# A change to a kernel

A Trainium2 kernel in raw Bass. Each change is traced through the code before it is run; then its result is given, and at the end why.

## The inputs

From the reference program:

~~~python
D_MODEL = 2048
BATCH = 1
SEQ = 256
DEPTH = 1
GRID_W = 64
MIX_WIDTH = D_MODEL
CONV_WIDTH = MIX_WIDTH // 2
NA_HEADS = 16
NA_HEAD_DIM = (MIX_WIDTH - CONV_WIDTH) // NA_HEADS
NA_WIDTH = NA_HEADS * NA_HEAD_DIM
CONV_KERNEL = 31
WIN_ROWS_MAX = 8
WIN_COLS = 16
D_FF = 4 * D_MODEL
IN_COLS = 2 * CONV_WIDTH + 3 * NA_WIDTH
RMS_EPS = 1e-6
LN_EPS = 1e-5
NEG_INF = -1e30
MLA_HEADS = 16
Q_LORA = 512
KV_LORA = 512
QK_NOPE = 128
QK_ROPE = 64
V_HEAD = 128
QK_HEAD = QK_NOPE + QK_ROPE
ROPE_THETA = 10000.0
Q_BLOCK = 128
SGU_WIDTH = D_MODEL
SGU_GROUPS = 8
SGU_GROUP_DIM = SGU_WIDTH // SGU_GROUPS
CHUNK = 128
PEER_HEADS = 8
N_KEYS = 128
N_EXPERTS = N_KEYS * N_KEYS
PEER_TOPK = 16
KEY_DIM = 128
TOKEN_BLOCK = 128
EPS = 1e-6
OFF_CQ = Q_LORA
OFF_CKV = OFF_CQ + KV_LORA
OFF_KPE = OFF_CKV + QK_ROPE
OFF_SGU = OFF_KPE + 2 * SGU_WIDTH
IN_COLS_2 = OFF_SGU + 2 * D_MODEL
_drawn_inputs = setup_inputs
def setup_inputs(seed=0):
    out = dict(first_inputs(seed))
    for name, value in second_inputs(seed + 1).items():
        if name != "x":
            out[name + "_2"] = value
    return out
def setup_inputs(seed=0):
    import zlib
    import numpy as np
    out = dict(_drawn_inputs(seed))
    spreads = {}
    factors = {'b_dw': 3.148,
     'conv_ln_b': 4.581,
     'rpb': 6.706,
     'g_norm1_2': 2.685,
     'g_q_a_2': 8.0,
     'g_kv_a_2': 5.564,
     'sgu_ln_g_2': 5.312,
     'sgu_ln_b_2': 26.381,
     'b_spatial_2': 3.853,
     'b_gate_2': 22.818,
     'g_norm2_2': 8.0}
    for name, (base, spread) in spreads.items():
        noise = np.random.default_rng([zlib.crc32(name.encode()), seed]).standard_normal(out[name].shape)
        drawn = base * np.exp(spread * noise) if base else spread * noise
        out[name] = __import__('jax').numpy.asarray(drawn.astype(out[name].dtype))
    for name, factor in factors.items():
        out[name] = (out[name] * factor).astype(out[name].dtype)
    return out
~~~

## The kernel

This version passes the check below. Parts that the changes do not touch are left out, as marked.

~~~python
from contextlib import ExitStack
import concourse.bass as bass
import numpy as np
from concourse import mybir
F32 = mybir.dt.float32
F32R = mybir.dt.float32r
I32 = mybir.dt.int32
U32 = mybir.dt.uint32
ACT = mybir.ActivationFunctionType
ALU = mybir.AluOpType
AX = mybir.AxisListType
P = 128
T = 256
NH = T // P
D = 2048
DC = D // P
CW = D // 2
CC = CW // P
TAPS = 31
PADT = T + TAPS - 1
HEADS, HD = 16, 64
GRID_W, WR, WC = 64, 8, 16
ROWS = T // GRID_W
FF = 4 * D
QUARTERS = FF // D
LORA, NOPE, ROPE, VH = 512, 128, 64, 128
QK = NOPE + ROPE
LC = LORA // P
GROUPS, GD = 8, 256
PH, NKEYS, TOPK = 8, 128, 16
PICKS = PH * TOPK
RING = 4
KPE_W = 256
GR = 8
NEG = -1e30
C_ID, C_NA, C_CAUSAL, C_TRIL, C_FREQ, C_IOTA = 0, 128, 384, 512, 640, 672
C_KEPT = 688
C_ALL = 800
VECS = [("pre_mix_g", DC), ("pre_mlp_g", DC), ("g_norm1_2", DC), ("g_norm2_2", DC), ("conv_ln_g", CC),
        ("conv_ln_b", CC), ("b_dw", CC), ("g_q_a_2", LC), ("g_kv_a_2", LC), ("b_spatial_2", GROUPS)]
VEC_AT = {}
_at = 0
for _name, _n in VECS:
    VEC_AT[_name] = _at
    _at += _n
VEC_ROWS = _at
# ... lines 47 to 52 left out
    window = np.where((key >= start) & (key < start + WC), 0.0, NEG)
# ... lines 54 to 56 left out
    half = ROPE // 2
# ... lines 58 to 72 left out
class Core:
    def __init__(self, nc, ctx):
        self.nc, self.stage = nc, 0
        self.past = []
        self.tiles = 0
        self.outs = 0
        self.ahead = 0
        self.paired = 0
        def sem(name):
            return ctx.enter_context(nc.semaphore(name))
        self.at = (nc.sbuf_base + 31) // 32 * 32
        sb = self.place
        self.const = sb("const", [P, C_KEPT])
        self.vec = sb("vec", [P, VEC_ROWS])
        self.small = sb("small", [P, 64])
        self.ring = sb("ring", [P, RING, 4, 512])
        self.wh = sb("wh", [P, 2, 4, 512], F32R)
        self.wl = sb("wl", [P, 2, 4, 512], F32R)
        self.x = sb("x", [P, NH, D])
        self.th = sb("th", [P, DC, T], F32R)
        self.tl = sb("tl", [P, DC, T], F32R)
        self.ps = ctx.enter_context(nc.psum_tensor("ps", [P, 8, 512], F32))
        self.landed = [sem(f"slab_landed{i}") for i in range(RING)]
        self.high_ready = sem("high_ready")
        self.low_ready = sem("low_ready")
        self.slabs_used = sem("slabs_used")
        self.outs_free = sem("outs_free")
        self.factor = self.small[:, 40:42]
        self.ident = self.const[:, C_ID:C_ID + P]
        self.arena = self.at
    def place(self, name, shape, dt=F32, at=None):
        at = self.at if at is None else self.arena + at
        size = 4 * int(np.prod(shape[1:]))
        self.at = at + (size + 31) // 32 * 32
        return self.nc.alloc_sbuf_tensor_at(name, shape, dt, offset=at)
    def scratch(self, at, *buffers):
        self.at = self.arena + at
        return [self.place(f"{b[0]}_{self.stage}", *b[1:]) for b in buffers]
    def v(self, name, chunk=0, n=1):
        return self.vec[:, VEC_AT[name] + chunk:VEC_AT[name] + chunk + n]
    def new(self, *names):
        self.stage += 1
        sems = [self.nc.alloc_semaphore(f"{n}_{self.stage}") for n in names]
        self.past += sems
        return sems
# ... lines 118 to 121 left out
            def _(pool):
                first = 0
                for n in range(1, len(ids) + 1):
                    if n == len(ids) or ids[n] != ids[n - 1] + 1:
                        pool.sem_clear(range(ids[first], ids[n - 1] + 1))
                        first = n
# ... lines 128 to 130 left out
    def load_slab(self, sp, dma, tile, i, first=False):
        if not first:
            sp.wait_ge(self.low_ready, (tile - 1) * (2 * RING) + (2 * i + 2))
        src = dma(i)
        if isinstance(src, tuple):
            for n in range(2):
                sp.dma_start(self.ring[:, i, :, n * T:(n + 1) * T], src[n]).then_inc(self.landed[i], 16)
            return
        sp.dma_start(self.ring[:, i, :, 0:src.shape[-1]], src).then_inc(self.landed[i], 16)
    def split_high(self, act, tile, i, w=512):
        act.wait_ge(self.landed[i], tile * 16 + (self.paired * 16 + 16))
        act.wait_ge(self.slabs_used, tile * RING + (i + 1))
        for two in (slice(0, 2), slice(2, 4)):
            self.nc.scalar.copy(self.wh[:, i % 2, two, 0:w], self.ring[:, i, two, 0:w]).then_inc(self.high_ready, 1)
    def split_low(self, dve, tile, i, w=512):
        for part, two in enumerate((slice(0, 2), slice(2, 4))):
            dve.wait_ge(self.high_ready, tile * (2 * RING) + (2 * i + part + 1))
            self.nc.vector.tensor_tensor(self.wl[:, i % 2, two, 0:w], self.ring[:, i, two, 0:w],
                                         self.wh[:, i % 2, two, 0:w].bitcast(F32), ALU.subtract).then_inc(self.low_ready, 1)
    def multiply_slab(self, pe, tile, i, out, th, tl, chunk, start, stop, w=512):
        mm = self.nc.tensor.matmul
# ... lines 152 to 163 left out
def tile_view(w, col, width=512):
    rows = w.rearrange("(s c p) n -> s p c n", c=4, p=P)
    def slab(i):
        return rows[i, :, :, bass.ds(col, width)]
    return slab
# ... lines 169 to 180 left out
def dense(core, name, n, source, evacuate, nexts, w=512, dve_slab=None, before=None,
          act_tile=None, dve_tile=None, act_slab=None, pool_part=None, after_slab=None, pe_slab=None, block=None, p0=0):
    nc, base, outs = core.nc, core.tiles, core.outs
    split = core.ahead
    core.ahead = 1 if nexts is not None else 0
# ... lines 186 to 192 left out
        block = block or local.enter_context(nc.Block())
# ... lines 194 to 263 left out
            def _(pool):
                pool_part(pool)
# ... lines 266 to 289 left out
def transpose_split(core, src, chunks, hi, lo, sems, scale=None):
    nc = core.nc
    turned, high, low = sems
    def psum(c):
        return core.ps[:, 4 + c % 4, 0:T]
    def pe_part(pe, first=0, end=chunks):
        for c in range(first, end):
            if c >= 4:
                pe.wait_ge(low, c - 3)
            for half in range(NH):
                last = nc.tensor.transpose(psum(c)[:, half * P:(half + 1) * P],
                                           src[:, half, c * P:(c + 1) * P], core.ident)
            last.then_inc(turned, 1)
    def act_part(act, first=0, end=chunks):
        for c in range(first, end):
            act.wait_ge(turned, c + 1)
            kw = {} if scale is None else {"scale": scale(c)}
            nc.scalar.activation(hi[:, c, :], psum(c), ACT.Copy, **kw).then_inc(high, 1)
    def dve_part(dve):
        for c in range(chunks):
            dve.wait_ge(high, c + 1)
            h = hi[:, c, :].bitcast(F32)
            if scale is None:
                nc.vector.tensor_tensor(lo[:, c, :], psum(c), h, ALU.subtract).then_inc(low, 1)
            else:
                nc.vector.scalar_tensor_tensor(out=lo[:, c, :], in0=psum(c), scalar=scale(c), in1=h,
                                               op0=ALU.mult, op1=ALU.subtract).then_inc(low, 1)
    return pe_part, act_part, dve_part
def rms_factor(nc, dve, step, ms, out, tmp, width, eps, mean_ready, rooted, k):
    nc.vector.tensor_scalar(ms, ms, 1.0 / width, eps, ALU.mult, ALU.add).then_inc(mean_ready, 1)
    dve.wait_ge(rooted, k)
    step(nc.vector.reciprocal(out, tmp))
    step(nc.vector.tensor_tensor(tmp, out, out, ALU.mult))
    step(nc.vector.tensor_tensor(tmp, tmp, ms, ALU.mult))
    step(nc.vector.tensor_scalar(tmp, tmp, -0.5, 1.5, ALU.mult, ALU.add))
    step(nc.vector.tensor_tensor(out, out, tmp, ALU.mult))
def newton_root(nc, step, ms, out, tmp):
    step(nc.vector.reciprocal(out, tmp))
    step(nc.vector.tensor_tensor(tmp, out, out, ALU.mult))
# ... lines 329 to 368 stand in the diff
    ms, rf, tmp, parts, parts_x = (core.small[:, a:b] for a, b in ((0, 2), (2, 4), (4, 6), (16, 24), (24, 32)))
    steps, mean_ready, rooted, x_ready, x_turned, x_high, x_low, x_sums = core.new(
        "dve_steps", "mean_ready", "rooted", "x_ready", "x_turned", "x_high", "x_low", "x_sums")
    parity = 0
    def bank(c):
        return core.ps[:, 4 + c % 4, 0:T]
# ... lines 375 to 380 left out
        def _(sp):
            for i in range(RING):
                core.load_slab(sp, nexts, base + 1, i)
    @block.tensor
    def _(pe):
        def turn(c):
            if c % 4 == 0:
                pe.wait_ge(x_ready, c // 2 + 2)
            if c >= 4:
                pe.wait_ge(x_low, c - 3)
            for half in range(NH):
                last = nc.tensor.transpose(bank(c)[:, half * P:(half + 1) * P], x[:, half, c * P:(c + 1) * P], core.ident)
            last.then_inc(x_turned, 1)
# ... lines 394 to 447 left out
    def _(dve):
        step = Steps(dve, steps)
# ... lines 450 to 457 left out
        def low(q):
# ... lines 459 to 463 left out
        for when in gained_when:
            dve.wait_ge(*when)
        mean(parts)
        dve.wait_ge(rooted, 1)
# ... lines 468 to 475 left out
        dve.wait_ge(x_sums, 2 * 4)
        mean(parts_x)
        dve.wait_ge(rooted, 2)
# ... lines 479 to 528 stand in the diff
        core.local = local
        pe_part, act_part, dve_part = transpose_split(core, src, chunks, hi, lo,
                                                      core.new("turned", "high", "low"), scale)
        block = local.enter_context(nc.Block())
# ... lines 533 to 535 left out
def mlp_stage(core, block, w_up, w_down, gain_row, gains, total, gained, nexts, scratch, junk):
    nc, base, outs = core.nc, core.tiles - 1, core.outs - 1
    parts = core.small[:, 16:24]
# ... lines 539 to 541 left out
    done, core.ahead, LAST = RING + core.ahead, 1, QUARTERS - 1
# ... lines 543 to 546 left out
    with ExitStack() as local:
        core.local = local
        cleared, squared, turned, f_high, f_low, gains_in, added, summed, scaled = core.new(
# ... lines 550 to 570 left out
            def turn(q, n):
                pe.wait_ge(squared, q * (2 * NT) + 2 * n + 2)
                pe.wait_ge(f_low, q * (2 * NT) + 2 * n + 2)
                for half in range(NH):
                    for j in range(4):
                        last = nc.tensor.transpose(core.ps[:, 4 + half, j * P:(j + 1) * P],
                                                   square[:, n % 2, half, j * P:(j + 1) * P], core.ident)
                    last.then_inc(turned, 1)
# ... lines 579 to 631 left out
        def _(pool):
            nc.gpsimd.memset(total[:], 0.0).then_inc(cleared, 1)
            with pool.Fori(0, QUARTERS) as q:
                for n in range(NT):
                    pool.wait_ge(core.outs_free, (q * (2 * NT) + (outs + n)) * 2 + 6)
                    for half in range(NH):
                        r = relu[:, n % 2, half, :]
                        nc.gpsimd.tensor_tensor(square[:, n % 2, half, :], r, r, ALU.mult).then_inc(squared, 1)
# ... lines 640 to 689 left out
def load_biases(sp, rpb, bias, biases_in, n):
    row, k = n // ROWS, n % ROWS
    half, r = row // (P // GRID_W), row % (P // GRID_W)
    src = bass.AP(rpb.tensor, (WR - 1 + k - row) * (2 * WC - 1) + WC - GRID_W,
# ... lines 694 to 708 left out
def mixing_source(w_in, w_out, s):
    t, r = mixing_slab(s)
    if t < PAIR_TILES:
        at = (0 if t < 4 else 2 * CW) + t % 4 * T
        return tile_view(w_in, at, T)(r), tile_view(w_in, at + CW, T)(r)
# ... lines 714 to 725 stand in the diff
        "conv_low", "stat_steps")
    (qk_turned, qk_laid, scored, masked, peaked, exps, inverted, evened, probs_turned, probs_laid, mixed, a_high, a_low) = core.new(
        "qk_turned", "qk_laid", "scored", "masked", "peaks_ready", "exps_ready", "inverted", "probs_even", "probs_turned",
        "probs_laid", "mixed", "attended_high", "attended_low")
    gains_in, summed, scaled = core.new("gain_rows_in", "squares_summed", "branch_scaled")
    biases_in = (upper_biases_in, lower_biases_in)
    parts = core.small[:, 16:24]
# ... lines 733 to 741 left out
    def bank(t, half):
        return core.ps[:, 2 * (t % 2) + half, :]
    def chunks(z, g):
        return z[:, 4 * g:4 * g + 4, :]
    def mix_bank(g):
# ... lines 747 to 752 stand in the diff
    @block.sync
    def _(sp):
# ... lines 755 to 760 stand in the diff
            if s < 2 * RING:
                some_biases(ROWS + 2 * (s - RING), 2)
            elif s < 3 * RING:
                some_biases(2 * ROWS + s - RING, 1)
            if s == IN_SLABS + RING:
                sp.wait_ge(silu, 2)
                sp.dma_start(b.gains[:], gain_row.partition_broadcast(P)).then_inc(gains_in, 16)
        for i in range(RING):
            core.load_slab(sp, nexts, base + MIX_TILES, i)
    @block.gpsimd
    def _(pool):
# ... lines 772 to 789 stand in the diff
            for c in range(2):
                for half in range(NH):
                    last = turn(core.ps[:, 4, c * T + half * P:c * T + (half + 1) * P],
                                b.raw[:, t % 2, half, T + c * P:T + (c + 1) * P], core.ident)
            last.then_inc(gated_turned, 1)
# ... lines 795 to 813 stand in the diff
            pe.wait_ge(probs_laid, h)
            for k in range(NH):
# ... lines 816 to 819 left out
        def weigh_values(g):
            pe.wait_ge(*evacuated(8 + g // 2))
            pe.wait_ge(probs_laid, 4 * g + 4)
# ... lines 823 to 829 stand in the diff
                pe.wait_ge(var_in, 1)
            for h in range(4 * g, 4 * g + 4):
                at, c = h % 2 * HD, h // 2 % 2
# ... lines 833 to 836 left out
        def sum_conv(p):
            pe.wait_ge(ones_in, 1)
            pe.wait_ge(taps, 2 * TAPS * (p + 1))
# ... lines 840 to 843 left out
        def sum_squares():
            for c in range(CC):
# ... lines 846 to 855 stand in the diff
            if s in (5, 9, 13, 17):
                turn_gated(s // RING - 1)
            if 23 <= s < 23 + HEADS:
# ... lines 859 to 866 left out
                sum_squares()
            if 38 <= s < 42:
# ... lines 869 to 876 stand in the diff
                    if t >= 2:
                        act.wait_ge(gated_turned, t - 1)
                    nc.scalar.activation(b.raw[:, t % 2, half, T:], bank(t, half)[:, T:], ACT.Sigmoid,
                                         scale=f).then_inc(gates_ready, 1)
                elif t < 8:
                    if t < 6:
                        act.wait_ge(gated_turned, t - 1)
                    else:
                        act.wait_ge(qk_turned, 2 * (t - 5))
                    nc.scalar.activation(b.raw[:, t % 2, half, :], bank(t, half), ACT.Copy, scale=f).then_inc(core.outs_free, 1)
                else:
                    nc.scalar.activation(b.v[:, half, (t - 8) * 512:(t - 7) * 512], bank(t, half), ACT.Copy,
                                         scale=f).then_inc(core.outs_free, 1)
        def lay_gated(t):
            act.wait_ge(gated_turned, t + 1)
            nc.scalar.copy(b.ut[:, 2 * t:2 * t + 2, side:side + T],
# ... lines 893 to 899 stand in the diff
        def exponents(h):
            act.wait_ge(peaked, h + 1)
            for half in range(NH):
                nc.scalar.activation(b.s[:, h % 2, half, :], b.s[:, h % 2, half, :], ACT.Exp,
                                     bias=b.peak[:, h % 2, half:half + 1],
                                     accum_out=b.total[:, h, half:half + 1]).then_inc(exps, 1)
        def squares_of_conv():
            for g in range(2):
                act.wait_ge(centred, g + 1)
                nc.scalar.activation(chunks(b.sq, g), chunks(b.xc, g), ACT.Square).then_inc(squared, 1)
        def sigmoids():
            for c in range(CC):
                act.wait_ge(normed, c // 4 + 1)
                nc.scalar.activation(b.raw_sq[:, c, :], b.xc[:, c, :], ACT.Sigmoid, scale=core.v("conv_ln_g", c),
                                     bias=core.v("conv_ln_b", c)).then_inc(sig, 1)
# ... lines 915 to 917 left out
        def attended_high(g):
            act.wait_ge(mixed, g + 1)
            nc.scalar.copy(core.th[:, CC + 2 * g:CC + 2 * g + 2, :], mix_bank(g)).then_inc(a_high, 1)
# ... lines 921 to 925 left out
        def sums(t):
            act.wait_ge(*used(t))
            if t > IN_TILES:
                act.wait_ge(core.outs_free, (t + outs) * 2 + 4)
            square(t, 1).then_inc(summed, 1)
            act.wait_ge(scaled, t - IN_TILES + 1)
# ... lines 932 to 939 stand in the diff
                lay_gated(s // RING - 1)
            if 22 <= s < 38 and s % RING in (2, 3):
# ... lines 942 to 946 left out
            if s == laid_at[-1] + 4:
                act.wait_ge(var_in, 1)
                nc.scalar.activation(ROOT, VAR, ACT.Sqrt).then_inc(rooted, 1)
# ... lines 950 to 962 left out
        nc.scalar.activation(core.small[:, 60:61], core.ident[:, 0:1], ACT.Sqrt)
        sums(MIX_TILES - 1)
# ... lines 965 to 970 stand in the diff
                o = b.raw[:, t % 2, half, T:]
                nc.vector.scalar_tensor_tensor(out=o, in0=bank(t, half)[:, 0:T], scalar=core.factor[:, half:half + 1], in1=o,
                                               op0=ALU.mult, op1=ALU.mult).then_inc(core.outs_free, 1)
        def some_taps(n0, n1):
            for n in range(n0, n1):
                c, k = work[n]
                if k == 0:
                    dve.wait_ge(pads, 2)
                    dve.wait_ge(gated_laid, c // 2 + 1)
                else:
                    dve.wait_ge(taps, n - 1)
# ... lines 982 to 986 left out
                                                          op0=ALU.mult, op1=ALU.add)
                ins_.then_inc(taps, 1)
# ... lines 989 to 995 stand in the diff
            o = b.s[:, h % 2].rearrange("p a (r k) -> p (a r) k", k=GRID_W)
            i = core.ps[:, 5, :].rearrange("p (r k) -> p r k", k=GRID_W)
            nc.vector.scalar_tensor_tensor(out=o, in0=i, scalar=scale, in1=m, op0=ALU.mult, op1=ALU.add).then_inc(masked, 1)
            dve.wait_ge(masked, h + 1)
            nc.vector.tensor_reduce(b.peak[:, h % 2, :], b.s[:, h % 2], AX.X, ALU.max, negate=True).then_inc(peaked, 1)
# ... lines 1001 to 1036 left out
        def conv_low(g):
            dve.wait_ge(c_high, g + 1)
            tt(chunks(core.tl, g), chunks(b.conv, g), chunks(core.th, g).bitcast(F32), ALU.subtract).then_inc(c_low, 1)
        def attended_low(g):
            dve.wait_ge(a_high, g + 1)
            c = slice(CC + 2 * g, CC + 2 * g + 2)
            tt(core.tl[:, c, :], mix_bank(g), core.th[:, c, :].bitcast(F32), ALU.subtract).then_inc(a_low, 1)
        def branch_scale(t):
            if t == IN_TILES:
                dve.wait_ge(gains_in, 16)
            dve.wait_ge(*used(t))
            tt(b.mix[:, 0, cols(t)], bank(t, 0), b.gains[:, cols(t)], ALU.mult).then_inc(scaled, 1)
# ... lines 1049 to 1056 stand in the diff
                variance()
            if 24 <= s < 24 + HEADS:
# ... lines 1059 to 1102 left out
    outs = core.outs
# ... lines 1104 to 1107 left out
    squares, = core.scratch(junk, ("junk", [P, 4, LORA]))
# ... lines 1109 to 1111 left out
    ms, rf, tmp = core.small[:, 0:4], core.small[:, 4:8], core.small[:, 8:12]
    freq = core.const[:, C_FREQ:C_FREQ + 32]
    def bank(c):
        return core.ps[:, 4 + c % 4, 0:T]
# ... lines 1116 to 1139 left out
    def by_vector(dve, slab, step=[]):
        if not step:
            step.append(Steps(dve, done))
        step = step[0]
# ... lines 1144 to 1206 left out
    nc, base, outs = core.nc, core.tiles, core.outs
    split, core.ahead = core.ahead, 1
# ... lines 1209 to 1212 left out
        def _(sp):
            for u in range(1, 4):
                for i in range(RING):
                    core.load_slab(sp, source(u), base + u, i)
            for i in range(RING):
                core.load_slab(sp, nexts, base + 4, i)
        @block.tensor
        def _(pe):
            for part in range(2):
                with pe.Fori(0, 2) as u:
                    for i in range(RING):
                        tile = u + (base + 2 * part)
                        pe.wait_ge(core.outs_free, u * 8 + (outs + 8 * part + i) * 2 + 2)
                        core.multiply_slab(pe, tile, i, 2 * (i % 2), ch, cl, LC * part, True, True, width(8 * part))
# ... lines 1227 to 1242 left out
        def _(dve):
            for s in range(split, 16):
                core.split_low(dve, base + s // RING, s % RING, width(s))
            core.split_low(dve, base + 4, 0)
# ... lines 1247 to 1250 left out
    outs = core.outs
    (turned, w_ready, sums, sums_dve, centred, mean_ready, rooted, done, scaled, normed, mixed, read) = core.new(
        "turned", "w_ready", "sums_by_act", "sums_by_dve", "centred", "mean_ready", "rooted", "dve_done",
        "scaled", "normed", "mixed", "read")
    wt, junk = core.scratch(scratch, ("w_spatial_t", [P, GROUPS, P]), ("junk", [P, D]))
    mean, ms, rf, tmp = (core.small[:, k:k + 2] for k in (12, 14, 16, 18))
# ... lines 1257 to 1291 left out
        for half in range(NH):
# ... lines 1293 to 1296 left out
    def by_vector(dve, slab, step=[]):
        if not step:
            step.append(Steps(dve, done))
        step = step[0]
# ... lines 1301 to 1340 left out
    nc, base, outs = core.nc, core.tiles, core.outs
    split, core.ahead = core.ahead, 1
    n, tiles = 2 * D // 512, D // 512
    slabs = n * RING
    steps, lead = HEADS + 3, 2
    scale = QK ** -0.5
# ... lines 1347 to 1349 left out
        core.local = local
# ... lines 1351 to 1360 left out
        block = local.enter_context(nc.Block())
# ... lines 1362 to 1463 left out
        def _(pool):
            nc.gpsimd.memset(masks[:, P:2 * P], 0.0).then_inc(masks_made, 1)
            for b in (0, 2):
                nc.gpsimd.tensor_copy(masks[:, b * P:(b + 1) * P], core.const[:, C_CAUSAL:C_CAUSAL + P]).then_inc(masks_made, 1)
# ... lines 1468 to 1535 left out
    half, h, v = u // PH, u % PH, core.nc.vector
# ... lines 1537 to 1564 left out
    step.all(v.scalar_tensor_tensor(out=b.expert_f[:], in0=b.keys_of[:, 0, where], scalar=float(NKEYS),
                                    in1=b.keys_of[:, 1, where], op0=ALU.mult, op1=ALU.add))
# ... lines 1567 to 1580 left out
    nc, base, outs = core.nc, core.tiles, core.outs
    split, core.ahead = core.ahead, 0
    x, W = core.x, 512
    ms, tmp, parts = core.small[:, 0:2], core.small[:, 4:6], core.small[:, 16:24]
# ... lines 1585 to 1589 left out
        core.local = local
# ... lines 1591 to 1600 left out
        def bank(c):
            return core.ps[:, 4 + c % 4, 0:T]
# ... lines 1603 to 1616 left out
            def turn_x(q):
                pe.wait_ge(core.outs_free, (q + outs) * 2 + 6)
                for c in range(4 * q, 4 * q + 4):
                    if q:
                        pe.wait_ge(x_low, c - 3)
                    for half in range(NH):
                        last = nc.tensor.transpose(bank(c)[:, half * P:(half + 1) * P], x[:, half, c * P:(c + 1) * P],
                                                   core.ident)
                    last.then_inc(x_turned, 1)
# ... lines 1626 to 1728 left out
        def _(pool):
            pool.wait_ge(p.picked, 1)
            for n in range(GR):
                if n < RING:
                    pool.wait_ge(core.low_ready, (base + 7) * (2 * RING) + (2 * n + 2))
                else:
                    pool.wait_ge(core.slabs_used, (base + 7) * RING + (RING + 1 + n % 2))
                gather_row(nc, p, n, peer_u)
# ... lines 1737 to 1781 left out
def peer_stage(core, block, p, peer_u, peer_v, counts, gain, out):
    nc = core.nc
    UNITS, KB, SLOTS, HALF = NH * PH, 1024, 6, D // 2
    v_rows = peer_v.rearrange("(a b) d -> a b d", a=NKEYS)
    v_pieces = peer_v.rearrange("e (c n) -> (e c) n", c=2)
    with ExitStack() as local:
        core.local = local
# ... lines 1789 to 1799 left out
        landed, rows = p.landed, p.rows
        place = core.place
# ... lines 1802 to 1819 left out
        ms, rf, tmp, sums_of = core.small[:, 0:2], core.small[:, 2:4], core.small[:, 4:6], core.small[:, 16:24]
# ... lines 1821 to 1982 left out
            def turn(half):
                pe.wait_ge(p.picked, (half + 1) * PH)
                if half:
                    pe.wait_ge(columns, 2)
                for n in range(2):
                    last = nc.tensor.transpose(core.ps[:, 6, n * P:(n + 1) * P], p.keys_of[:, n, half_of(half)], core.ident)
                last.then_inc(turned, 1)
                pe.wait_ge(weighted, half + 1)
                nc.tensor.transpose(core.ps[:, 6, 2 * P:3 * P], weight[:, half_of(half)], core.ident).then_inc(turned, 1)
# ... lines 1992 to 2043 left out
        def _(act):
# ... lines 2045 to 2123 left out
            for half in range(NH):
                act.wait_ge(piece_used, NH * PICKS - NH + half + 1)
                nc.scalar.activation(result[:, half, HALF:D], summed[:, half, :], ACT.Square,
                                     accum_out=sums_of[:, 4 * half + 2:4 * half + 3]).then_inc(sums, 1)
            for n in range(2 * NH):
# ... lines 2129 to 2131 left out
                nc.scalar.activation(result[:, half, c], left[:, half, c], ACT.Square,
                                     accum_out=sums_of[:, 4 * half + q:4 * half + q + 1]).then_inc(sums, 1)
# ... lines 2134 to 2136 left out
def build(nc, ins, out):
    with ExitStack() as ctx:
        core = Core(nc, ctx)
        KB = 1024
        place = core.place
        w_in, w_out, w_up, w_down = (ins[n][0] for n in ("w_in", "w_out", "w_up", "w_down"))
# ... lines 2143 to 2150 left out
        m.wdw_t = place("w_dw_turned", [P, CC, 32], at=25536)
        m.stat = place("stats", [P, 3, T], at=26560)
        m.ones = place("ones", [P, P], at=29632)
        m.peak = place("peaks", [P, 2, NH], at=30144)
# ... lines 2155 to 2169 stand in the diff
                                            scale=core.factor[:, half:half + 1])
# ... lines 2171 to 2177 stand in the diff
        mlp_gain = place("post_mlp_g_rows", [P, D], at=64 * KB)
        when = mlp_stage(core, block, w_up, w_down, ins["post_mlp_g"][0], mlp_gain, total, mlp, tile_view(w_in2, 0), 0, junk)
# ... lines 2180 to 2229 left out
        p.th = place("x_turned_high", [P, DC, T], F32R, at=0)
        p.tl = place("x_turned_low", [P, DC, T], F32R, at=16 * KB)
# ... lines 2232 to 2234 left out
        p.rows = place("expert_rows", [P, GR, D], at=-112 * KB)
# ... lines 2236 to 2243 left out
        p.squares = place("squares", [P, 2, 512], at=44 * KB)
# ... lines 2245 to 2248 left out
        block = ctx.enter_context(nc.Block())
# ... lines 2250 to 2264 left out
    arrays, ins = {}, {}
# ... lines 2266 to 2271 left out
        ins[name] = nc.dram_tensor(f"in_{name}", a.shape, _mybir.dt.from_np(a.dtype), kind="ExternalInput").ap()
    arrays["shape_constants"] = shape_constants()
    ins["shape_constants"] = nc.dram_tensor("shape_constants", (P, C_ALL), F32, kind="ExternalInput").ap()
# ... lines 2275 to 2280 left out
~~~

## The check

Each version is built for the chip and then run in the instruction-level simulator with its race detector on. The run must end, and the outputs must be finite and agree with the reference within bounds. A version can fail by a data race, a semaphore race, a deadlock, NaN or inf, wrong values, a read of memory that it has not written, or a refusal by the build. The simulator fills memory that was never written with NaN and refuses most reads of bytes that still belong to an earlier tile. The race detector takes semaphore waits and drains, with what follows from them, as order. Queue order serves between TensorE's matmuls and transposes, except in the row-tile case below; on another engine it does not order a compute instruction's write after an earlier compute instruction's read, whatever the distance. It also counts as data races, when nothing orders them, two engines on one PSUM bank and 32-partition quadrant, reads included; two matmuls from different row tiles of one tiling mode into one bank and quadrant; and two Pool instructions in which different Q7 cores both read or both write the same 16 partitions, the cores being counted from each operand's start partition. A wait on an engine's compute instruction covers its earlier compute instructions. Most reads of SBUF or PSUM bytes last written under another tensor's name are refused, padding included.

## Change 1, to the kernel above

~~~diff
--- before.py
+++ after.py
@@ -329,40 +329,6 @@
     step(nc.vector.tensor_tensor(tmp, tmp, ms, ALU.mult))
     step(nc.vector.tensor_scalar(tmp, tmp, -0.5, 1.5, ALU.mult, ALU.add))
     step(nc.vector.tensor_tensor(out, out, tmp, ALU.mult))
-def first_norm_stage(core, gain_name, scratch):
-    nc, x = core.nc, core.x
-    NQ, W = 4, D // 4
-    with ExitStack() as local:
-        core.local = local
-        done, mean_ready, rooted, x_sums, turned, high, low = core.new(
-            "dve_done", "mean_ready", "rooted", "x_sums", "turned", "high", "low")
-        squares, = core.scratch(scratch, ("square_junk", [P, D]))
-        ms, tmp, parts = core.small[:, 0:2], core.small[:, 4:6], core.small[:, 16:24]
-        pe_part, act_part, dve_part = transpose_split(core, x, DC, core.th, core.tl, (turned, high, low),
-                                                      lambda c: core.v(gain_name, c))
-        block = local.enter_context(nc.Block())
-        @block.scalar
-        def _(act):
-            for q in range(NQ):
-                act_part(act, 4 * q, 4 * q + 4)
-                for half in range(NH):
-                    n = NQ * half + q
-                    nc.scalar.activation(squares[:, (n % 4) * W:(n % 4 + 1) * W], x[:, half, q * W:(q + 1) * W], ACT.Square,
-                                         accum_out=parts[:, n:n + 1]).then_inc(x_sums, 1)
-                    if half == 0:
-                        act.wait_ge(x_sums, 2 * q + 1)
-            act.wait_ge(mean_ready, 1)
-            nc.scalar.activation(tmp, ms, ACT.Sqrt).then_inc(rooted, 1)
-        @block.vector
-        def _(dve):
-            step = Steps(dve, done)
-            dve_part(dve)
-            dve.wait_ge(x_sums, 2 * NQ)
-            step(nc.vector.tensor_reduce(ms, parts.rearrange("p (h q) -> p h q", h=NH), AX.X, ALU.add))
-            rms_factor(nc, dve, step, ms, core.factor, tmp, D, 1e-6, mean_ready, rooted, 1)
-        @block.tensor
-        def _(pe):
-            pe_part(pe)
 def residual_tile_stage(core, block, gained, gained_when, eps, gain_name, junk, nexts=None, evacuate=None, next_w=512):
     nc, base, outs, x = core.nc, core.tiles, core.outs, core.x
     core.ahead = 1
@@ -479,50 +445,6 @@
         newton_root(nc, step, ms, core.factor, tmp)
     core.tiles += 1
     core.outs += 1
-def setup_stage(core, ins, first, turned_taps):
-    nc = core.nc
-    with ExitStack() as local:
-        core.local = local
-        const_in, rows_in, taps_in, x_in, turned, copied = core.new(
-            "const_in", "rows_in", "taps_in", "x_in", "turned", "copied")
-        rows, taps = core.scratch(0, ("vec_rows", [VEC_ROWS, P]), ("taps_rows", [TAPS, CW]))
-        block = local.enter_context(nc.Block())
-        @block.sync
-        def _(sp):
-            sp.dma_start(core.const[:], ins["shape_constants"][:, 0:C_KEPT]).then_inc(const_in, 16)
-            sp.dma_start(core.x[:], ins["x"][0].rearrange("(h p) d -> p h d", p=P)).then_inc(x_in, 16)
-            sp.wait_ge(x_in, 16)
-            sp.wait_ge(rows_in, 16 * len(VECS))
-            for i in range(RING):
-                core.load_slab(sp, first, 0, i, first=True)
-        @block.tensor
-        def _(pe):
-            pe.wait_ge(const_in, 16)
-            pe.wait_ge(rows_in, 16 * len(VECS))
-            nc.tensor.transpose(core.ps[:, 0, 0:VEC_ROWS], rows[:], core.ident[0:VEC_ROWS, 0:VEC_ROWS]).then_inc(turned, 1)
-            pe.wait_ge(taps_in, 16)
-            for c in range(CC):
-                last = nc.tensor.transpose(core.ps[:, 1, c * 32:c * 32 + TAPS], taps[:, c * P:(c + 1) * P],
-                                           core.ident[0:TAPS, 0:TAPS])
-            last.then_inc(turned, 1)
-        @block.scalar
-        def _(act):
-            for name, n in VECS:
-                at = VEC_AT[name]
-                src = ins[name][0]
-                if len(src.shape) == 1:
-                    src = src.rearrange("(c p) -> c p", p=P)
-                act.dma_start(rows[at:at + n, :], src).then_inc(rows_in, 16)
-            act.dma_start(taps[:], ins["w_dw"][0]).then_inc(taps_in, 16)
-        @block.vector
-        def _(dve):
-            nc.vector.memset(core.small[:, 0:1], 0.0).then_inc(core.slabs_used, 2)
-            nc.vector.memset(core.small[:, 1:2], 0.0).then_inc(core.outs_free, 4)
-            dve.wait_ge(turned, 1)
-            nc.vector.tensor_copy(core.vec[:], core.ps[:, 0, 0:VEC_ROWS]).then_inc(copied, 1)
-            dve.wait_ge(turned, 2)
-            nc.vector.tensor_copy(turned_taps[:, :, 0:TAPS],
-                                  core.ps[:, 1, 0:CC * 32].rearrange("p (c k) -> p c k", k=32)[:, :, 0:TAPS]).then_inc(copied, 1)
 def split_stage(core, src, chunks, hi, lo, scale=None):
     nc = core.nc
     with ExitStack() as local:
@@ -714,12 +636,18 @@
     if t < IN_TILES:
         return tile_view(w_in, 4 * CW + (t - 8) * 512)(r)
     return tile_view(w_out, (t - IN_TILES) * 512)(r)
-def mixing_stage(core, block, w_in, w_out, rpb, gain_row, nexts, b):
-    nc, base, outs = core.nc, core.tiles, core.outs
-    split, core.ahead = core.ahead, 1
+def mixing_stage(core, block, ins, nexts, b):
+    nc, base, outs, x = core.nc, core.tiles, core.outs, core.x
+    w_in, w_out, rpb, gain_row = (ins[n][0] for n in ("w_in", "w_out", "rpb", "post_mix_g"))
+    core.ahead = 1
+    const_in, rows_in, taps_in, x_in, rows_turned, rows_copied, taps_turned, taps_copied = core.new(
+        "const_in", "rows_in", "taps_in", "x_in", "rows_turned", "rows_copied", "taps_turned", "taps_copied")
+    x_turned, x_high, x_low, x_sums, mean_ready, x_rooted, factored = core.new(
+        "x_turned", "x_high", "x_low", "x_sums", "mean_ready", "x_rooted", "factor_steps")
+    ms, tmp, x_parts = core.small[:, 0:2], core.small[:, 4:6], core.small[:, 24:32]
     scale, side = HD ** -0.5, (TAPS - 1) // 2
-    (upper_biases_in, lower_biases_in, biases_masked, gates_ready, pads, ones_in, gated_turned, gated_laid, taps) = core.new(
-        "upper_biases_in", "lower_biases_in", "biases_masked", "gates_ready", "pads", "ones_in", "gated_turned", "gated_laid",
+    (upper_biases_in, lower_biases_in, windows_made, gates_ready, pads, ones_in, gated_turned, gated_laid, taps) = core.new(
+        "upper_biases_in", "lower_biases_in", "windows_made", "gates_ready", "pads", "ones_in", "gated_turned", "gated_laid",
         "taps_done")
     (mean, centred, squared, var, var_in, rooted, normed, sig, affine, silu, c_high, c_low, stat_steps) = core.new(
         "mean", "centred", "squared", "var", "var_in", "rooted", "normed", "sigmoid", "affine", "silu_ready", "conv_high",
@@ -747,6 +675,10 @@
         return core.ps[:, MIX_BANKS[g], :].rearrange("p (c t) -> p c t", c=2)
     def cols(t):
         return slice((t - IN_TILES) * 512, (t - IN_TILES + 1) * 512)
+    def x_bank(c):
+        return core.ps[:, 4 + c % 4, 0:T]
+    def x_gain(c):
+        return core.v("pre_mix_g", c)
     def head_biases(h):
         m = b.bias[:, h]
         return bass.AP(m.tensor, m.offset + GRID_W - 1, [list(m.ap[0]), [GRID_W, NH * ROWS], [-1, GRID_W]])
@@ -755,6 +687,12 @@
         def some_biases(n0, n):
             for k in range(n0, n0 + n):
                 load_biases(sp, rpb, b.bias, biases_in, k)
+        sp.dma_start(core.const[:], ins["shape_constants"][:, 0:C_KEPT]).then_inc(const_in, 16)
+        sp.dma_start(x[:], ins["x"][0].rearrange("(h p) d -> p h d", p=P)).then_inc(x_in, 16)
+        sp.wait_ge(x_in, 16)
+        sp.wait_ge(rows_in, 16 * len(VECS))
+        for s in range(RING):
+            core.load_slab(sp, lambda i: mixing_source(w_in, w_out, s), 0, s, first=True)
         some_biases(0, ROWS)
         for s in range(RING, MIX_SLABS):
             core.load_slab(sp, lambda i: mixing_source(w_in, w_out, s), base + s // RING, s % RING)
@@ -772,18 +710,49 @@
         nc.gpsimd.memset(b.ut[:, :, 0:side], 0.0).then_inc(pads, 1)
         nc.gpsimd.memset(b.ut[:, :, side + T:], 0.0).then_inc(pads, 1)
         nc.gpsimd.memset(b.ones[:], 1.0 / CW).then_inc(ones_in, 1)
-        window = core.const[:, C_NA:C_NA + T].unsqueeze(1).broadcast_to([P, 2, T])
-        for half in range(NH):
-            pool.wait_ge(biases_in[half], 16 * ROWS * NH)
-            for h in range(0, HEADS, 2):
-                pool.wait_ge(core.slabs_used, (6 + 4 * half + h // 4) + 3)
-                nc.gpsimd.tensor_tensor(b.bias[:, h:h + 2, half, :], b.bias[:, h:h + 2, half, :], window,
-                                        ALU.add).then_inc(biases_masked, 1)
-        pool.wait_ge(biases_masked, HEADS)
+        pool.wait_ge(pads, 2)
+        pool.wait_ge(ones_in, 1)
+        step = Steps(pool, windows_made)
+        for odd in range(2):
+            o = slice((1 - odd) * HD, (2 - odd) * HD)
+            mine = core.const[o, C_ID + (1 - odd) * GRID_W:C_ID + (2 - odd) * GRID_W]
+            reach = core.const[o, C_NA:C_NA + T]
+            reach = bass.AP(reach.tensor, reach.offset + GRID_W - 1, [list(reach.ap[0]), [GRID_W, ROWS], [-1, GRID_W]])
+            for n in range(2):
+                z = b.qk[o, n, odd]
+                step(nc.gpsimd.tensor_copy(z[:, 0].rearrange("p (r k) -> p r k", k=GRID_W),
+                                           mine.unsqueeze(1).broadcast_to([HD, ROWS, GRID_W])))
+                step(nc.gpsimd.tensor_copy(z[:, 1].rearrange("p (r k) -> p r k", k=GRID_W), reach))
         pool.wait_ge(mixed, len(MIX_BANKS))
     @block.tensor
     def _(pe):
         mm, turn = nc.tensor.matmul, nc.tensor.transpose
+        def turn_x(q):
+            for c in range(4 * q, 4 * q + 4):
+                if c >= 4:
+                    pe.wait_ge(x_low, c - 3)
+                for half in range(NH):
+                    last = turn(x_bank(c)[:, half * P:(half + 1) * P], x[:, half, c * P:(c + 1) * P], core.ident)
+                last.then_inc(x_turned, 1)
+        def turn_taps():
+            pe.wait_ge(taps_in, 16)
+            for c in range(CC):
+                last = turn(core.ps[:, 2, c * 32:c * 32 + TAPS], b.taps_rows[:, c * P:(c + 1) * P], core.ident[0:TAPS, 0:TAPS])
+            last.then_inc(taps_turned, 1)
+        def first_slab(i):
+            for k in range(4):
+                pe.wait_ge(x_low, 4 * i + k + 1)
+                if k % 2 == 0:
+                    pe.wait_ge(core.low_ready, 2 * i + k // 2 + 1)
+                for half in range(NH):
+                    hi, lo = (z[:, 4 * i + k, half * P:(half + 1) * P] for z in (core.th, core.tl))
+                    wh, wl = core.wh[:, i % 2, k], core.wl[:, i % 2, k]
+                    mm(bank(0, half), hi, wh, start=i == 0 and k == 0, stop=False)
+                    mm(bank(0, half), hi, wl, start=False, stop=False)
+                    last = mm(bank(0, half), lo, wh, start=False, stop=i == RING - 1 and k == 3)
+                if k == 1 and i < 3:
+                    turn_x(i + 1)
+            last.then_inc(core.slabs_used, 1)
         def turn_gated(t):
             pe.wait_ge(*evacuated(t))
             pe.wait_ge(gated_laid, t)
@@ -795,19 +764,20 @@
         def turn_heads(u):
             pe.wait_ge(*evacuated(4 + u // 2))
             pe.wait_ge(gated_laid, 4)
-            pe.wait_ge(qk_laid, u)
+            pe.wait_ge(qk_laid, 2 * u)
             for c in range(2):
                 for half in range(NH):
                     last = turn(core.ps[:, 4, c * T + half * P:c * T + (half + 1) * P],
                                 b.raw[:, u // 2 % 2, half, c * T + u % 2 * P:c * T + (u % 2 + 1) * P], core.ident)
             last.then_inc(qk_turned, 1)
         def score(h):
-            at = h % 2 * HD
-            pe.wait_ge(qk_laid, h // 2 + 1)
+            z = b.qk[:, h // 2 % 2, h % 2]
+            pe.wait_ge(windows_made, 8)
+            pe.wait_ge(qk_laid, h + 1)
             pe.wait_ge(masked, h)
             for half in range(NH):
-                last = mm(core.ps[:, 5, half * T:(half + 1) * T], b.qk[at:at + HD, h // 2, 0, half * P:(half + 1) * P],
-                          b.qk[at:at + HD, h // 2, 1, :], start=True, stop=True)
+                last = mm(core.ps[:, 5, half * T:(half + 1) * T], z[:, 0, half * P:(half + 1) * P], z[:, 1, :],
+                          start=True, stop=True)
             last.then_inc(scored, 1)
         def turn_probs(h):
             pe.wait_ge(evened, h + 1)
@@ -823,7 +793,7 @@
             if g == 0:
                 pe.wait_ge(masked, HEADS)
             elif g == 1:
-                pe.wait_ge(qk_laid, HEADS // 2)
+                pe.wait_ge(qk_laid, HEADS)
             elif g == 2:
                 pe.wait_ge(probs_laid, HEADS)
             else:
@@ -846,10 +816,22 @@
                 pe.wait_ge(squared, c // 4 + 1)
                 last = mm(core.ps[:, 7, T:2 * T], b.ones[:], b.sq[:, c, :], start=c == 0, stop=c == CC - 1)
             last.then_inc(var, 1)
+        pe.wait_ge(const_in, 16)
+        pe.wait_ge(rows_in, 16 * len(VECS))
+        turn(core.ps[:, 0, 0:VEC_ROWS], b.vec_rows[:], core.ident[0:VEC_ROWS, 0:VEC_ROWS]).then_inc(rows_turned, 1)
+        pe.wait_ge(x_in, 16)
+        turn_x(0)
         for s in range(MIX_SLABS):
             t, r = mixing_slab(s)
             if r == 0:
                 pe.wait_ge(core.outs_free, (t + outs) * 2 + 2)
+            if s < RING:
+                first_slab(s)
+                if s == 1:
+                    turn_taps()
+                continue
+            if s == RING:
+                pe.wait_ge(taps_copied, 1)
             if t >= IN_TILES:
                 pe.wait_ge(*((c_low, r + 1) if r < 2 else (a_low, 2 * (r - 1))))
             core.multiply_slab(pe, base + s // RING, s % RING, 2 * (t % 2), core.th, core.tl, 4 * r, r == 0, r == RING - 1)
@@ -869,8 +851,30 @@
                 weigh_values(s - 38)
     @block.scalar
     def _(act):
+        def x_high_part(q):
+            act.wait_ge(rows_copied, 1)
+            for c in range(4 * q, 4 * q + 4):
+                act.wait_ge(x_turned, c + 1)
+                nc.scalar.activation(core.th[:, c, :], x_bank(c), ACT.Copy, scale=x_gain(c)).then_inc(x_high, 1)
+        def x_squares(q):
+            for half in range(NH):
+                n = NH * q + half
+                if n >= 2:
+                    act.wait_ge(x_sums, n - 1)
+                nc.scalar.activation(b.x_squares[:, n % 2, :], x[:, half, q * 512:(q + 1) * 512], ACT.Square,
+                                     accum_out=x_parts[:, 4 * half + q:4 * half + q + 1]).then_inc(x_sums, 1)
+        for name, n in VECS:
+            at = VEC_AT[name]
+            src = ins[name][0]
+            if len(src.shape) == 1:
+                src = src.rearrange("(c p) -> c p", p=P)
+            act.dma_start(b.vec_rows[at:at + n, :], src).then_inc(rows_in, 16)
+        act.dma_start(b.taps_rows[:], ins["w_dw"][0]).then_inc(taps_in, 16)
+        act.wait_ge(x_in, 16)
         def read_out(t):
             act.wait_ge(*used(t))
+            if t == 0:
+                act.wait_ge(factored, 6)
             for half in range(NH):
                 f = core.factor[:, half:half + 1]
                 if t < 4:
@@ -893,7 +897,11 @@
                            core.ps[:, 4, :].rearrange("p (c t) -> p c t", c=2)).then_inc(gated_laid, 1)
         def lay_heads(u):
             act.wait_ge(qk_turned, u + 1)
-            nc.scalar.copy(b.qk[:, u, :, :], core.ps[:, 4, :].rearrange("p (c t) -> p c t", c=2)).then_inc(qk_laid, 1)
+            if u >= 2:
+                act.wait_ge(scored, 2 * (u - 1))
+            for odd in range(2):
+                o = slice(odd * HD, (odd + 1) * HD)
+                nc.scalar.copy(b.qk[o, u % 2, odd], core.ps[o, 4, :].rearrange("p (c t) -> p c t", c=2)).then_inc(qk_laid, 1)
         def lay_probs(h):
             act.wait_ge(probs_turned, h + 1)
             nc.scalar.copy(b.bias[:, h, :, :], core.ps[:, 6, :].rearrange("p (k t) -> p k t", k=2)).then_inc(probs_laid, 1)
@@ -932,8 +940,19 @@
             square(t, 0).then_inc(core.outs_free, 1)
         for s in range(MIX_SLABS):
             core.paired = min(s // RING + 1, PAIR_TILES)
-            if s >= split:
-                core.split_high(act, base + s // RING, s % RING)
+            if s in (0, 2, 3):
+                x_high_part(max(s - 1, 0))
+            core.split_high(act, base + s // RING, s % RING)
+            if s == 2:
+                x_squares(0)
+            if s == 3:
+                x_high_part(3)
+                x_squares(1)
+            if s == RING:
+                x_squares(2)
+                x_squares(3)
+                act.wait_ge(mean_ready, 1)
+                nc.scalar.activation(tmp, ms, ACT.Sqrt).then_inc(x_rooted, 1)
             if s % RING == 0 and 0 < s <= IN_SLABS:
                 read_out(s // RING - 1)
             if s in (7, 11, 15, 19):
@@ -965,6 +984,27 @@
     @block.vector
     def _(dve):
         tt = nc.vector.tensor_tensor
+        def x_low_part(q):
+            for c in range(4 * q, 4 * q + 4):
+                dve.wait_ge(x_high, c + 1)
+                nc.vector.scalar_tensor_tensor(out=core.tl[:, c, :], in0=x_bank(c), scalar=x_gain(c),
+                                               in1=core.th[:, c, :].bitcast(F32), op0=ALU.mult,
+                                               op1=ALU.subtract).then_inc(x_low, 1)
+        def copy_taps():
+            dve.wait_ge(taps_turned, 1)
+            nc.vector.tensor_copy(b.wdw_t[:, :, 0:TAPS],
+                                  core.ps[:, 2, 0:CC * 32].rearrange("p (c k) -> p c k", k=32)[:, :, 0:TAPS]).then_inc(taps_copied, 1)
+        def x_factor():
+            step = Steps(dve, factored)
+            dve.wait_ge(x_sums, 2 * 4)
+            step(nc.vector.tensor_reduce(ms, x_parts.rearrange("p (h q) -> p h q", h=NH), AX.X, ALU.add))
+            nc.vector.tensor_scalar(ms, ms, 1.0 / D, 1e-6, ALU.mult, ALU.add).then_inc(mean_ready, 1)
+            dve.wait_ge(x_rooted, 1)
+            newton_root(nc, step, ms, core.factor, tmp)
+        nc.vector.memset(core.small[:, 8:9], 0.0).then_inc(core.slabs_used, 2)
+        nc.vector.memset(core.small[:, 9:10], 0.0).then_inc(core.outs_free, 4)
+        dve.wait_ge(rows_turned, 1)
+        nc.vector.tensor_copy(core.vec[:], core.ps[:, 0, 0:VEC_ROWS]).then_inc(rows_copied, 1)
         def gate(t):
             for half in range(NH):
                 dve.wait_ge(gates_ready, 2 * t + half + 1)
@@ -989,7 +1029,8 @@
         def mask_and_peak(h):
             dve.wait_ge(scored, h + 1)
             if h == 0:
-                dve.wait_ge(biases_masked, HEADS)
+                for half in range(NH):
+                    dve.wait_ge(biases_in[half], 16 * ROWS * NH)
             if h >= 2:
                 dve.wait_ge(probs_turned, h - 1)
             m = head_biases(h)
@@ -1049,8 +1090,14 @@
             dve.wait_ge(summed, t - IN_TILES + 1)
             tt(b.mix[:, 1, cols(t)], bank(t, 1), b.gains[:, cols(t)], ALU.mult).then_inc(core.outs_free, 1)
         for s in range(MIX_SLABS):
-            if s >= split:
-                core.split_low(dve, base + s // RING, s % RING)
+            if s in (0, 2, 3):
+                x_low_part(max(s - 1, 0))
+            core.split_low(dve, base + s // RING, s % RING)
+            if s == 3:
+                x_low_part(3)
+                copy_taps()
+            if s == RING:
+                x_factor()
             if s in (5, 9, 13, 17):
                 gate(s // RING - 1)
             if s == laid_at[-1] + 4:
@@ -2155,15 +2202,16 @@
         m.total = place("totals", [P, HEADS, NH], at=30176)
         m.inverse = place("inverses", [P, HEADS, NH], at=30304)
         m.s = place("scores", [P, 2, NH, T], at=30720)
-        m.qk = place("heads_turned", [P, HEADS // 2, 2, T], at=34816)
+        m.qk = place("heads_turned", [P, 2, 2, 2, T], at=34816)
         m.v = place("values", [P, NH, CW], at=51200)
         m.sq = place("squares", [P, CC, T], at=51200)
         m.bias = place("biases", [P, HEADS, NH, T], at=61728)
         m.mix = place("mix_gained", [P, NH, D], at=0)
         m.gains = place("post_mix_g_rows", [P, D], at=16384)
         m.junk = junk = place("square_junk", [P, NH, 512], at=80 * KB)
-        setup_stage(core, ins, lambda i: mixing_source(w_in, w_out, i), m.wdw_t)
-        first_norm_stage(core, "pre_mix_g", 16 * KB)
+        m.vec_rows = place("vec_rows", [VEC_ROWS, P], at=8192)
+        m.taps_rows = place("taps_rows", [TAPS, CW], at=8192 + 512)
+        m.x_squares = place("x_squares", [P, 2, 512], at=51200)
         def scale_to(dst, func=ACT.Copy):
             def evacuate(act, t, half, psum):
                 return nc.scalar.activation(dst[:, half, bass.ds(t * 512, psum.shape[-1])], psum, func,
@@ -2171,7 +2219,7 @@
             return evacuate
         block_1 = ExitStack()
         block = block_1.enter_context(nc.Block())
-        when = mixing_stage(core, block, w_in, w_out, ins["rpb"][0], ins["post_mix_g"][0], tile_view(w_up, 0), m)
+        when = mixing_stage(core, block, ins, tile_view(w_up, 0), m)
         residual_tile_stage(core, block, m.mix, (when,), 1e-6, "pre_mlp_g", junk)
         total = place("mlp", [P, NH, D], at=48 * KB)
         mlp = place("mlp_gained", [P, NH, D], at=32 * KB)
~~~

### Trace

1. Hunks in order.
 - `first_norm_stage` is removed.
 - `setup_stage` is removed, with its own `nc.Block()`, its `const_in`, `rows_in`, `taps_in` and `x_in`, and the memsets that seed `slabs_used` by 2 and `outs_free` by 4.
 - `mixing_stage` takes `ins` and gains 15 semaphores. `biases_masked` becomes `windows_made`; `ms`, `tmp` and `x_parts` are columns 0:2, 4:6 and 24:32 of `small`.
 - `x_bank` (PSUM banks 4 to 7) and `x_gain` are added.
 - Sync issues the DMAs of `core.const` and `x`, then the first four slabs.
 - Pool drops the masking of `b.bias` and copies parts of `core.const` into `b.qk`.
 - TensorE gains `turn_x`, `turn_taps` (bank 2) and `first_slab`; `score` contracts 128 rows, and `qk_laid` counts double.
 - ScalarE gains `x_high_part`, `x_squares`, the row DMAs and the two half copies in `lay_heads`.
 - VectorE gains `x_low_part`, `copy_taps`, `x_factor` and the seeds; `mask_and_peak` waits for the bias DMAs.
 - `b.qk` shrinks to [P, 2, 2, 2, T]; `vec_rows`, `taps_rows` and `x_squares` are placed.

2. Seeds and slab flow. `split_high` for slab 0 waits for `landed[0]` >= 0*16 + (1*16 + 16) = 32. `mixing_source` gives a pair, so two DMAs give 32. It also waits for `slabs_used` >= 1, and the seed is 2. Slab 2 needs 3, which is the seed plus `first_slab(0)`. The seeds write columns 8 and 9 of `small`, away from `ms` and `tmp`. The counts meet.

3. Can the x pipeline lock? TensorE runs `turn_x(0)`, and then `first_slab(0)` needs `x_low` 1 and `low_ready` 1. ScalarE at s = 0 does `x_high_part(0)`, then slab 0; VectorE does the same with `x_low_part(0)`. After k = 1 comes `turn_x(1)`, whose chunks 4 to 7 wait for `x_low` 1 to 4. ScalarE at s = 2 needs `x_turned` 5 to 8, then `slabs_used` 3, which needs only `x_low` 4 and `low_ready` 2. In `first_slab(1)`, `x_low` 5 to 8 come from s = 2. In `first_slab(2)`, `x_low` 9 to 12 come from `x_high_part(2)` at s = 3, after `turn_x(2)`. Its k = 1 issues `turn_x(3)`, and `x_high_part(3)` follows `split_high` of slab 3, which needs `slabs_used` 4 = 2 + 2. `first_slab(3)` then has `x_low` 13 to 16. No cycle appears.

4. Is PSUM shared unsafely at the start? The row transpose writes bank 0, and VectorE copies it to `vec` with `rows_copied`. ScalarE's `x_high_part` waits for that, and TensorE's first product into bank 0 waits for `x_low` 1, later on VectorE than the copy. The taps go to bank 2; slab 4, the first of tile 1 (banks 2 and 3), waits for `taps_copied` 1. Both are ordered.

5. Factor. `x_sums` reaches 8 from four calls of `x_squares` with two halves each. In `x_factor` the reduce counts one step. The shown `newton_root` lines start like `rms_factor`, whose five steps would make `factored` 6; the rest of `newton_root` is left out. `read_out(0)` waits for 6.

6. Heads and windows. For odd = 0, `o` is partitions 64 to 127, and `lay_heads` writes partitions 0 to 63 of the same slot; for odd = 1 the halves swap. So two Pool copies fill the rows that the head does not occupy: repeated identity in `z[:, 0]`, reversed window in `z[:, 1]`. `head_biases` reads the stored bias backwards with offset `GRID_W - 1` and step -1; `reach` uses the same reversal, so the sum stands for the old addition. The scale of 0.125 leaves -1.25e29, still a full mask. Slot reuse: `lay_heads(2)` waits for `scored` 2, so heads 0 and 1 have been multiplied. `score(h)` waits for `windows_made` 8: 2 odds * 2 slots * 2 copies = 8. The consumer side is ordered.

7. Who writes the sources of those Pool copies? They are `mine = core.const[o, C_ID + ...]` and `reach = core.const[o, C_NA:C_NA + T]`. The only visible writer is `sp.dma_start(core.const[:], ins["shape_constants"][:, 0:C_KEPT]).then_inc(const_in, 16)`, on the sync queue of the same block. Which wait orders the Pool read after it?

8. Pool's program in full up to there: two memsets of `b.ut`, a memset of `b.ones`, `pool.wait_ge(pads, 2)`, `pool.wait_ge(ones_in, 1)`, and then `step(...)`. The line numbers show that `def _(pool)` is directly followed by the first memset, so no unseen line lies between. `pads` and `ones_in` are incremented by Pool's own memsets. `Steps(pool, windows_made)` is given only `windows_made`, which Pool's copies raise. None of these follows from `const_in`.

9. `const_in` is awaited by TensorE only, with `pe.wait_ge(const_in, 16)`. Before the change, the load stood in `setup_stage`'s separate Block. The old masking also waited for `biases_in` and `slabs_used`. Both went with the removed lines. The Trainium skill's overview says that engines run in parallel and synchronize only through semaphores, so nothing holds Pool back.

10. First trip by hand: odd = 0, n = 0 reads partitions 64 to 127, columns 64 to 127 of `const`. Pool has done three memsets of 120, 120 and 128 elements per partition, well under a microsecond or so each. The DMA carries 128 * 688 * 4 = 352,256 bytes, and the skill's DMA page gives about 2 µs of fixed cost plus the bytes. The read therefore falls while the DMA is in flight: an unordered read and write of the same SBUF bytes. The bytes are also probably not yet written.

11. Remaining places. `x_squares` at 51200 overlaps `b.v`, whose first write is in `read_out(8)` on ScalarE; `x_factor` has waited for `x_sums` 8, and `read_out(0)` for `factored` 6, so that is ordered. `x_parts` is reused only in the later stage.

12. Weighing. Everything else traced closes. The missing order between Pool's read of `core.const` and its load holds on every schedule. The unordered pair itself is a data race; a refusal for an unwritten read is the second possibility for the same line. The forecast is a data race.

Verdict before the run: it fails with a data race (chance of passing: 4 in 100).

### Result

The version read memory that it had not written, or went out of bounds.

~~~text
RuntimeError: Attempt to read data for sbuf tensor const_49 (id: 6) accessed memory that's uninitialized
~~~

## Trying a fix

Steps 7 to 9 found this fault: Pool's copies of `mine` and `reach` read `core.const`, the message's `const_49`, with no wait on `const_in`. Step 10's second possibility, an unwritten read, is what showed. Pool needs `const_in` at 16 before its first copy; one wait covers all eight.

~~~diff
--- before.py
+++ after.py
@@ -713,4 +713,5 @@
         pool.wait_ge(pads, 2)
         pool.wait_ge(ones_in, 1)
+        pool.wait_ge(const_in, 16)
         step = Steps(pool, windows_made)
         for odd in range(2):
~~~

The full count of 16 means the whole load of `core.const` has landed, so both source ranges are written and ordered before all eight copies. The load waits for nothing, so the new wait cannot lock, and `score` still gets `windows_made` 8. The remaining risk is a fault that the early stop hid: an overlap with a buffer placed in a left-out line, the race rules for copies on 64 partitions, or the reversed window's values. The traced counts speak for a pass. Chance of passing: 86 in 100.

The patched version passed the check.

The pass confirms that the missing wait was the only fault this check met: no lock, race or wrong value stood behind it. The patched version was not run on a chip. The wait cures the fault and adds no order beyond what the copies need. It gives up only the overlap of those copies with the load, and no part of the change. The printed lines show no other place to mend.

## Why change 1 failed

A semaphore orders a reader after a load only if the reader's wait follows from that load. The full 16 of `const_in` does so; the Trainium skill's DMA page says that only then has all the data landed. Before the change, `setup_stage`'s own Block stood between the load and Pool.

A chip would be harmed too: Pool could copy stale bytes into the identity and window rows that `score` multiplies (not run).

The trace in hindsight. Steps 7 to 10 reached the cause; step 12 chose the wrong class. It put "The unordered pair itself is a data race" first and the unwritten read second, though step 10 had already worked out that the read comes first. In the printed lines `core.const` has no writer before this DMA, and the check refuses most unwritten reads, these copies' included. Step 10's 352,256 bytes take about 0.8 µs at 436 GB/s on top of about 2 µs fixed, which puts the landing well after three short memsets.

Step 5 was wrong that the rest of `newton_root` is left out: the leading context lines of the first hunk print its last three steps, so five steps and the reduce make `factored` 6, as `read_out(0)` awaits.

To carry over. When a load moves from an earlier Block into the Block of its readers, check that each reading engine has a wait that follows from the load's semaphore. If nothing else ever wrote the buffer and the reader gets there sooner, expect this check to report an uninitialized read before a race.
